# A change to a kernel

A Trainium2 kernel in raw Bass. Each change is traced through the code before it is run; then its result is given, and at the end why.

## The inputs

From the reference program:

~~~python
D_MODEL = 1024
BATCH = 1
SEQ = 512
DEPTH = 1
ATTN_GROUPS = ((128, 1), (512, 4), (2048, 16))
ATTN_HEADS_PER_GROUP = 8
ATTN_HEAD_DIM = 64
ATTN_BLOCK = 128
N_ATTN_HEADS = len(ATTN_GROUPS) * ATTN_HEADS_PER_GROUP
ATTN_QKV_WIDTH = 3 * N_ATTN_HEADS * ATTN_HEAD_DIM
ATTN_OUT = ATTN_HEADS_PER_GROUP * ATTN_HEAD_DIM
GLA_HEADS = 4
GLA_DK = D_MODEL // 2
GLA_DV = D_MODEL
GLA_HK = GLA_DK // GLA_HEADS
GLA_HV = GLA_DV // GLA_HEADS
GLA_GATE_RANK = 16
GLA_TAU = 16.0
GLA_CHUNK = 64
D_FF = 4 * D_MODEL
N_BRANCHES = 2
EPS = 1e-6
_IN_SIZES = (ATTN_QKV_WIDTH, GLA_DK, GLA_DK, GLA_DV, GLA_DV, GLA_GATE_RANK, N_BRANCHES * D_MODEL)
D_IN = sum(_IN_SIZES)
_IN_OFFSETS = tuple(int(v) for v in np.cumsum(_IN_SIZES)[:-1])
DEPTH_2 = 2
HEAD_DIM = 64
A_Q_HEADS = 8
A_KV_HEADS = 2
A_GROUP = A_Q_HEADS // A_KV_HEADS
A_WINDOW = 128
A_BLOCK = 128
B_HEADS = 8
GRID_W = 64
NA_KH = 8
NA_KW = 16
RET_HEADS = 8
RET_DK = D_MODEL // RET_HEADS
RET_DV = 2 * D_MODEL // RET_HEADS
def setup_inputs(seed=0):
    out = dict(first_inputs(seed))
    for name, value in second_inputs(seed + 1).items():
        if name != "x":
            out[name + "_2"] = value
    return out
def setup_inputs(seed=0):
    import zlib
    import numpy as np
    out = dict(_drawn_inputs(seed))
    spreads = {}
    factors = {'norm1_g': 2.944,
     'attn_q_norm_g': 8.0,
     'attn_k_norm_g': 8.0,
     'gla_gate_bias': 3.038,
     'gla_out_norm_g': 6.776,
     'branch_gate_bias': 3.499,
     'norm2_g': 2.709,
     'attn_norm_e_2': 8.0,
     'q_norm_a_2': 8.0,
     'k_norm_a_2': 8.0,
     'sink_a_2': 4.782,
     'q_norm_b_2': 8.0,
     'k_norm_b_2': 8.0,
     'rpb_b_2': 38.458,
     'ret_norm_o_2': 4.055,
     'ret_gn_o_2': 27.605,
     'mlp_norm_2': 2.72}
    for name, (base, spread) in spreads.items():
        noise = np.random.default_rng([zlib.crc32(name.encode()), seed]).standard_normal(out[name].shape)
        drawn = base * np.exp(spread * noise) if base else spread * noise
        out[name] = __import__('jax').numpy.asarray(drawn.astype(out[name].dtype))
    for name, factor in factors.items():
        out[name] = (out[name] * factor).astype(out[name].dtype)
    return out
~~~

## The kernel

This version passes the check below. Parts that the changes do not touch are left out, as marked.

~~~python
from contextlib import ExitStack
import concourse.bass as bass
from concourse import mybir
F32 = mybir.dt.float32
F32R = mybir.dt.float32r
ALU = mybir.AluOpType
ACT = mybir.ActivationFunctionType
AX = mybir.AxisListType
P = 128
SEQ = 512
D = 1024
KD = D // P
NT = SEQ // P
# ... lines 14 to 17 left out
NEG = -1.0e30
E = 64
# ... lines 20 to 39 left out
    def up(self):
        self.n += 1
        return self.n + self.loop
# ... lines 43 to 125 left out
    even = [("att", "even", i) for i in range(32 + 3)]
# ... lines 127 to 152 left out
def build(nc, a, out, units, steps):
    with ExitStack() as ctx:
# ... lines 155 to 169 left out
        ones = sb("ones", [P, P])
# ... lines 171 to 183 left out
        psum = ctx.enter_context(nc.psum_tensor("psum", [P, 8, 512], F32))
        MB = psum[:, 7, :]
# ... lines 186 to 190 left out
        hi_done, lo_done = sem("hi_done"), sem("lo_done")
        unit_done, evacuated, posted = sem("unit_done"), sem("evacuated"), sem("posted")
        x_in, vec_in = [sem(f"x_in{i}") for i in range(KD)], sem("vec_in")
        const_done, vec_ready = sem("const_done"), sem("vec_ready")
        dve_step, act_step = sem("dve_step"), sem("act_step")
        norm_sq, norm_sum, norm_total, norm_rstd = sem("norm_sq"), sem("norm_sum"), sem("norm_total"), sem("norm_rstd")
# ... lines 197 to 201 left out
        NORMS = [("l1", "norm1_g", 0), ("ff0", "norm2_g", 0), ("l2", "attn_norm_e_2", 0), ("ff1", "mlp_norm_2", 0),
                 ("l3", "ret_norm_o_2", 0), ("ff2", "mlp_norm_2", KD)]
        ORDER = {n[0]: i for i, n in enumerate(NORMS)}
# ... lines 205 to 212 left out
        XB = psum[:, 6, :]
# ... lines 214 to 293 left out
        sinks, sinks_neg = place(8), place(8)
# ... lines 295 to 297 left out
        att_qk, att_sm, att_max, att_exp = sem("att_qk"), sem("att_sm"), sem("att_max"), sem("att_exp")
        att_norm, att_t, att_copy, att_pv = sem("att_norm"), sem("att_t"), sem("att_copy"), sem("att_pv")
        att_hi, att_lo, att_part = sem("att_hi"), sem("att_lo"), sem("att_part")
        items = []
        run_at = {}
# ... lines 303 to 325 left out
        def windowed(p):
            for n in range(NT):
                lo, hi = max(n - 1, 0), min(n + 2, NT)
                kv = p // 2
                items.append(dict(
                    run="even", kind="win", p=p, n=n, width=(hi - lo) * P, at=0, q=e_q[:, p, P * n:P * n + P],
                    k=[(e_k if kv == i else e_k2)[HALF[i], P * lo:P * hi] for i in range(2)],
                    bias=win_bias[:, :, P * (lo - n + 1):P * (hi - n + 1)],
                    blocks=[(slice(0, P), [e_v[:, b, E * kv:E * kv + E]] * 2) for b in range(lo, hi)],
                    unit=max(UNIT_OF["turn", "w_in_e_2", 0, VA], UNIT_OF["head", "w_in_e_2", 0, QA + P * p])))
        def neighbours(p):
            for n in range(NT):
                lo, hi = max(P * n - 64, 0), min(P * n + 192, SEQ)
                bias = near_first if n == 0 else near_last if n == NT - 1 else near_bias
                rows = [slice(64, P) if n == 0 else slice(0, P), slice(0, 64) if n == NT - 1 else slice(0, P)]
                v = n_v[p % 2]
                items.append(dict(
                    run="even", kind="near", p=p, n=n, width=hi - lo, at=64 if n == 0 else 0,
                    q=n_q[p % 2][:, P * n:P * n + P], k=[n_k[p % 2][HALF[i], lo:hi] for i in range(2)],
                    bias=bias[:, 2 * p:2 * p + 2, :],
                    blocks=[(rows[b], [v[rows[b], (n + b) % NT, E * i:E * i + E] for i in range(2)]) for b in range(2)],
                    unit=UNIT_OF["turn", "w_in_e_2", 0, VB + P * p]))
        run_at["even"] = len(items)
# ... lines 349 to 351 left out
        run_n = {r: sum(it["run"] == r for it in items) for r in run_at}
        for it in items:
            it["ps"], it["pts"] = (e_p, e_pt) if it["run"] != "dil" else (d_p, d_pt)
        def done_items(kind, pairs):
            return max(i for i, it in enumerate(items) if it["kind"] == kind and it["p"] < pairs) + 1
        def probabilities(g):
            it = items[g]
            p = it["ps"][g % len(it["ps"])]
            return p[:, :, it["at"]:it["at"] + it["width"]]
        def turned_p(g):
            it = items[g]
            return it["pts"][g % len(it["pts"])]
        def head_out(g, operand):
            it, src = items[g], MB[:, 0:P]
            p, n = it["p"], it["n"]
            if it["kind"] == "win":
                return operand[:, p, P * n:P * n + P], src
            if it["kind"] == "dil":
                return (operand[:, p, P * n:P * n + P].rearrange("p (i j) -> p j i", j=4),
                        src.rearrange("p (j i) -> p j i", j=4))
            o = operand[:, 4 + p, :].rearrange("p (r c) -> p c r", r=8)[:, 16 * n:16 * n + 16, :]
            return o, src.rearrange("p (c r) -> p c r", r=8)
# ... lines 374 to 387 left out
        FFNORMS = [ORDER[f"ff{i}"] for i in range(3)]
# ... lines 389 to 428 left out
        first_operand, second_operand = (hhi, hlo), (uhi, ulo)
# ... lines 430 to 438 left out
        def _(sp):
            def load(u):
                kt = units[u][4]
                if u >= 4:
                    sp.wait_ge(hi_done, u - 3)
                    sp.wait_ge(lo_done, u - 3)
                    if u - 4 in PAIRS:
                        sp.wait_ge(w_sums, 4 * pair_of(u - 4) + 4)
                src = a["packed"][u]
# ... lines 448 to 474 left out
        def _(pool):
            count = Count()
            def done(ins):
                ins.then_inc(const_done, 1)
                pool.wait_ge(const_done, count.up())
# ... lines 480 to 496 left out
            for j in range(4):
# ... lines 498 to 501 left out
                v = d_bias[r, P:2 * P]
                done(pool.affine_select(out=v, in_=v, compare_op=ALU.is_ge, fill=NEG, base=j, pattern=[[-1, P]],
                                        channel_multiplier=4))
                v = d_bias[r, 256:512].rearrange("p (g l) -> p g l", g=2)[:, :, 96:128]
                done(pool.affine_select(out=v, in_=v, compare_op=ALU.is_ge, fill=NEG, base=0, pattern=[[0, 2], [-1, 32]],
                                        channel_multiplier=1))
            pool.sem_inc(mask_ready, 1)
            def normalise(run):
                for g in range(run_at[run], run_at[run] + run_n[run]):
                    p, c = probabilities(g), cols[:, g % 4, :]
                    pool.wait_ge(att_part, g + 1)
                    part = c[:, 6:8].rearrange("p (i k) -> p i k", k=1).to_broadcast([P, 2, items[g]["width"]])
                    pool.tensor_tensor(p, p, part, ALU.mult).then_inc(att_norm, 1)
            done(pool.memset(g_mask[:, :, :], 0.0))
            for i, m in enumerate(HALVINGS[2:]):
                v = g_mask[:, i, :].rearrange("p (b h w) -> p b h w", h=2, w=m)[:, :, 1, :]
                done(pool.memset(v, 1.0))
# ... lines 519 to 522 left out
                    done(pool.affine_select(out=r, in_=r, compare_op=ALU.is_ge, fill=0.0, base=m - 1,
                                            pattern=[[2 * m, 16 // m], [0, m]], channel_multiplier=-1))
            for j in range(4):
                r = g_mask[32 * j:32 * j + 32, 5, :]
                done(pool.affine_select(out=r, in_=r, compare_op=ALU.not_equal, fill=1.0, base=0,
                                        pattern=[[-1, 32]], channel_multiplier=1))
            pool.sem_inc(g_mask_ready, 1)
            normalise("dil")
            pool.wait_ge(att_lo, done_items("dil", 4))
            done(pool.memset(g_pa[0:32, :], 1.0))
            pool.sem_inc(pa_ones, 1)
            pool.wait_ge(posted, last_up(0) + 1)
            done(pool.iota(win_dist, pattern=[[1, 3 * P]], base=-P, channel_multiplier=-1,
                           allow_small_or_imprecise_dtypes=True))
            pool.sem_inc(dist_pool, 1)
# ... lines 538 to 542 left out
            def within(out, src, w0, low):
                n = out.shape[2] // 8
                for h in range(0, HEADS, 2):
                    o, i = [v[:, h:h + 2, :].rearrange("p h (w r) -> p h w r", r=8) for v in (out, src)]
                    done(pool.affine_select(out=o, in_=i, compare_op=ALU.is_ge, fill=NEG,
                                            base=8 * w0 + 7 if low else 120 - 8 * w0,
                                            pattern=[[0, 2], [8 if low else -8, n], [0, 8]], channel_multiplier=-1 if low else 1))
            pool.wait_ge(rpb_in, 16)
            within(near_first, near_bias[:, :, 64:256], 8, True)
            within(near_first[:, :, 128:192], near_first[:, :, 128:192], 24, False)
            within(near_last, near_bias[:, :, 0:192], 0, False)
            within(near_last[:, :, 0:64], near_last[:, :, 0:64], 0, True)
            within(near_bias, near_bias, 0, True)
            within(near_bias, near_bias, 0, False)
            pool.sem_inc(near_masked, 1)
            normalise("even")
            def add_squares(n):
                for k in range(KD):
                    pool.wait_ge(norm_sq, KD * n + k + 1)
                    if k == 0:
                        pool.tensor_copy(squares, tmp[:, 0, :]).then_inc(norm_sum, 1)
                    else:
                        pool.wait_ge(norm_sum, KD * n + k)
                        pool.tensor_tensor(squares, squares, tmp[:, k % 2, :], ALU.add).then_inc(norm_sum, 1)
            add_squares(ORDER["ff1"])
# ... lines 568 to 574 left out
            add_squares(ORDER["ff2"])
        @block.scalar
        def _(act):
            chain = Count()
# ... lines 579 to 586 left out
            def continue_with(u):
# ... lines 588 to 591 left out
                if kind == "head":
                    act.wait_ge(head_sum, HEADU[u] + 1)
                    nc.scalar.activation(t, XB, ACT.Ln, bias=eps, scale=1.0 / 64).then_inc(act_step, 1)
                    act.wait_ge(act_step, chain.up())
                    nc.scalar.activation(t, t, ACT.Exp, scale=-0.5).then_inc(head_rstd, 1)
                if kind in GATES:
                    if kind == "silu":
                        nc.scalar.activation(t, s, ACT.Abs).then_inc(gate_abs, 1)
                    else:
# ... lines 601 to 603 left out
                        nc.scalar.activation(s, s, ACT.Relu, scale=-1.0, bias=b).then_inc(gate_abs, 1)
                    act.wait_ge(gate_abs, GATEU[u] + 1)
                    nc.scalar.activation(t, t, ACT.Exp, scale=-1.0).then_inc(act_step, 1)
                    act.wait_ge(act_step, chain.up())
                    nc.scalar.activation(t, t, ACT.Ln, bias=1.0).then_inc(gate_ln, 1)
                if kind == "up":
                    nc.scalar.activation(t, s, ACT.Square).then_inc(act_step, 1)
                    act.wait_ge(act_step, chain.up())
                    nc.scalar.copy(first_operand[0][:, which, :], t).then_inc(up_hi, 1)
# ... lines 613 to 617 left out
            def gate(u):
                t = tmp[:, u % 2, :]
                act.wait_ge(gate_log, GATEU[u] + 1)
                nc.scalar.activation(t, t, ACT.Exp, scale=1.0 if units[u][0] == "silu" else -1.0).then_inc(gate_exp, 1)
            def ret(h, part):
                if part == 0:
# ... lines 624 to 629 left out
                    nc.scalar.activation(r_kb, kt[:, 1:4, :], ACT.Copy, scale=r_z[:, 8 + h:9 + h]).then_inc(ret_kz, 1)
                if part == 3:
# ... lines 632 to 636 left out
                    if h != WHOLE:
# ... lines 638 to 640 left out
                        nc.scalar.copy(square_sum(first_operand, h)[0], r_sq[:, 0, :]).then_inc(ret_sq_hi, 1)
                if part == 4:
                    act.wait_ge(ret_var, h + 1)
                    nc.scalar.activation(r_rstd, MB, ACT.Ln, bias=const[:, 1:2], scale=1.0 / (2 * P)).then_inc(act_step, 1)
                    act.wait_ge(act_step, chain.up())
                    nc.scalar.activation(r_rstd, r_rstd, ACT.Exp, scale=-0.5).then_inc(ret_rstd, 1)
            def rates_load():
                act.wait_ge(norm_lo, KD * (ORDER["ff1"] + 1))
                for i, rate in enumerate(("decay_fwd_o_2", "decay_bwd_o_2")):
                    act.dma_start(r_lg[:, 8 * i:8 * i + 8], a[rate].partition_broadcast(P)).then_inc(rate_in, 16)
            def rates(i):
                if i == 0:
                    act.wait_ge(rate_in, 32)
                    nc.scalar.activation(r_lt, r_lg, ACT.Abs).then_inc(act_step, 1)
                    act.wait_ge(act_step, chain.up())
                    nc.scalar.activation(r_lt, r_lt, ACT.Exp, scale=-1.0).then_inc(act_step, 1)
                    act.wait_ge(act_step, chain.up())
                    nc.scalar.activation(r_lt, r_lt, ACT.Ln, bias=1.0).then_inc(rate_ready, 1)
# ... lines 659 to 664 left out
            def copy_turned(g):
                it, pt = items[g], turned_p(g)
# ... lines 667 to 669 left out
                if it["kind"] == "dil" and it["w1"] < P:
                    w0, w1 = it["w0"], it["w1"]
                    nc.scalar.copy(pt[:, :, 0:w0], psum[:, 4:6, 0:w0])
                    nc.scalar.copy(pt[0:w1, :, 256:512], psum[0:w1, 4:6, 256:512]).then_inc(att_copy, 1)
                else:
                    w = {"dil": SEQ, "near": 256, "win": it["width"]}[it["kind"]]
                    nc.scalar.copy(pt[:, :, 0:w], psum[:, 4:6, 0:w]).then_inc(att_copy, 1)
            def exponentials(g):
                it, p, c = items[g], probabilities(g), cols[:, g % 4, :]
                act.wait_ge(att_max, g + 1)
                for i in range(2):
                    if it["kind"] == "win":
                        h = 2 * it["p"] + i
                        nc.scalar.activation(c[:, 4 + i:5 + i], sinks[:, h:h + 1], ACT.Exp, bias=c[:, i:i + 1])
                    ins = nc.scalar.activation(p[:, i, :], p[:, i, :], ACT.Exp, bias=c[:, i:i + 1],
                                               accum_out=c[:, 2 + i:3 + i])
                ins.then_inc(att_exp, 1)
            def head_hi(g):
                act.wait_ge(att_pv, g + 1)
                o, src = head_out(g, (second_operand if items[g]["kind"] == "dil" else first_operand)[0])
                nc.scalar.copy(o, src).then_inc(att_hi, 1)
            def att(run, s, k=None):
                at, count = run_at[run], run_n[run]
                if run == "dil":
# ... lines 694 to 699 left out
                    if k == 1 and s == count:
                        act.wait_ge(att_lo, at + count)
# ... lines 702 to 720 left out
            def lg(t):
# ... lines 722 to 724 left out
                act.wait_ge(act_step, chain.up())
                nc.scalar.activation(l, l, ACT.Exp, scale=-1.0).then_inc(act_step, 1)
                act.wait_ge(act_step, chain.up())
                nc.scalar.activation(l, l, ACT.Ln, bias=1.0).then_inc(lg_ln, 1)
            def gla(h, part):
                b = g_bs[:, h, :]
                def decayed(n):
                    act.wait_ge(gl_d, 8 * h + n + 1)
                    z = g_z[n % 4] if n < 7 else g_kb
                    nc.scalar.activation(z, z, ACT.Exp, scale=1.0 / 16).then_inc(gl_e, 1)
                for n in {-1: (0, 1), 0: (2,), 1: (3,), 3: (4,), 4: (5,), 5: (6,)}.get(part, ()):
                    decayed(n)
                if part == 7:
                    act.wait_ge(gl_level, GL * h + 4)
                    nc.scalar.activation(g_qb, b, ACT.Exp, scale=1.0 / 16)
                    nc.scalar.activation(g_last, b.rearrange("p (c t) -> p c t", c=NT)[:, :, P - 1], ACT.Exp,
                                         scale=1.0 / 16).then_inc(gl_e, 1)
# ... lines 742 to 751 left out
                if part == 12:
# ... lines 753 to 755 left out
                    nc.scalar.activation(g_rstd, MB, ACT.Ln, bias=eps, scale=1.0 / (2 * P)).then_inc(act_step, 1)
                    act.wait_ge(act_step, chain.up())
                    nc.scalar.activation(g_rstd, g_rstd, ACT.Exp, scale=-0.5).then_inc(gl_rstd, 1)
# ... lines 759 to 934 left out
        def _(dve):
# ... lines 936 to 1091 left out
            def rates(i):
                if i == 0:
# ... lines 1094 to 1097 left out
                    dve.wait_ge(dve_step, chain.up())
                    dve.tensor_scalar(r_lt, r_lg, -1.0, None, ALU.mult).then_inc(dve_step, 1)
                    dve.wait_ge(dve_step, chain.up())
# ... lines 1101 to 1107 left out
                if i == 2:
                    for h in range(HEADS):
                        ins = dve.tensor_scalar(r_tab[:, h, :], r_dist, r_lt[:, 8 + h:9 + h], None, ALU.mult)
                    ins.then_inc(dve_step, 1)
                    dve.wait_ge(dve_step, chain.up())
                if i == 3:
                    for h in range(HEADS):
                        ins = dve.scalar_tensor_tensor(out=r_tab[:, h, :], in0=r_dist, scalar=r_lg[:, h:h + 1],
                                                       in1=r_tab[:, h, :], op0=ALU.mult, op1=ALU.min)
                    ins.then_inc(ret_exp, 1)
            def ret(h, part):
# ... lines 1119 to 1131 left out
                if part == 1:
                    updates = [psum[:, b, 2 * P * i:2 * P * i + 2 * P] for b in (2, 3, 7) for i in range(2)]
                    for n, (which, src, old) in enumerate(((0, 0, None), (1, 1, 0), (3, 2, None), (4, 3, 3), (2, 4, 1), (5, 5, 4))):
# ... lines 1135 to 1137 left out
                        if old is None:
                            dve.tensor_copy(new, updates[src]).then_inc(ret_state, 1)
                        else:
                            c = 16 + h + (8 if which > 2 else 0)
                            dve.wait_ge(ret_state, 6 * h + n)
                            dve.scalar_tensor_tensor(out=new, in0=r_s[:, old, :], scalar=r_z[:, c:c + 1], in1=updates[src],
                                                     op0=ALU.mult, op1=ALU.add).then_inc(ret_state, 1)
                if part == 3:
                    dve.wait_ge(ret_sq, 2 * h + 2)
                    dve.tensor_tensor(r_sq[:, 0, :], r_sq[:, 0, :], r_sq[:, 1, :], ALU.add).then_inc(ret_total, 1)
# ... lines 1148 to 1151 left out
                if part in (4, 5):
# ... lines 1153 to 1156 left out
                    for i in (part - 4,):
# ... lines 1158 to 1163 left out
                        dve.wait_ge(dve_step, chain.up())
                        dve.tensor_copy(hhi[:, j, :], y).then_inc(dve_step, 1)
                        dve.wait_ge(dve_step, chain.up())
                        dve.tensor_tensor(hlo[:, j, :], y, hhi[:, j, :].bitcast(F32), ALU.subtract).then_inc(ret_out, 1)
            def softmax(g):
                it, p, c = items[g], probabilities(g), cols[:, g % 4, :]
                if it["kind"] == "win" and it["n"] == 0:
                    if it["p"] == 0:
                        dve.wait_ge(dist_pool, 2)
                    for i in range(2):
                        ins = dve.tensor_scalar(win_bias[:, i, :], win_dist, -2.0 ** -(2 * it["p"] + i + 1), None, ALU.mult)
                    ins.then_inc(dve_step, 1)
                    dve.wait_ge(dve_step, chain.up())
# ... lines 1177 to 1183 left out
                if it["kind"] == "dil":
                    w0, w1 = it["w0"], it["w1"]
                    own = d_bias[:, 256 - w0:256].rearrange("p (i k) -> p i k", i=1).to_broadcast([P, 2, w0])
                    dve.tensor_tensor(p[:, :, 0:w0], psum[:, 2:4, 0:w0], own, ALU.add)
                    o, src = [v.rearrange("p i (g l) -> p i g l", g=2) for v in
                              (p[:, :, w0:w0 + 2 * w1], psum[:, 2:4, w0:w0 + 2 * w1])]
                    later = d_bias[:, 256:512].rearrange("p (i g l) -> p i g l", i=1, g=2)[:, :, :, P - w1:P]
                    ins = dve.tensor_tensor(o, src, later.to_broadcast([P, 2, 2, w1]), ALU.add)
                else:
                    ins = dve.tensor_tensor(p, psum[:, 2:4, 0:it["width"]], it["bias"], ALU.add)
                ins.then_inc(att_sm, 1)
                dve.wait_ge(att_sm, g + 1)
                if it["kind"] != "win":
                    dve.tensor_reduce(c[:, 0:2], p, AX.X, ALU.max, negate=True).then_inc(att_max, 1)
                else:
                    dve.tensor_reduce(c[:, 0:2], p, AX.X, ALU.max, negate=True).then_inc(dve_step, 1)
                    dve.wait_ge(dve_step, chain.up())
                    h = 2 * it["p"]
                    dve.tensor_tensor(c[:, 0:2], c[:, 0:2], sinks_neg[:, h:h + 2], ALU.min).then_inc(att_max, 1)
            def normalise(g):
                it, p, c = items[g], probabilities(g), cols[:, g % 4, :]
                dve.wait_ge(att_exp, g + 1)
                den = c[:, 2:4]
                if it["kind"] == "win":
                    dve.tensor_tensor(c[:, 4:6], den, c[:, 4:6], ALU.add).then_inc(dve_step, 1)
                    dve.wait_ge(dve_step, chain.up())
                    den = c[:, 4:6]
                dve.reciprocal(c[:, 6:8], den).then_inc(att_part, 1)
            def head_lo(g):
                dve.wait_ge(att_hi, g + 1)
                hi, lo = second_operand if items[g]["kind"] == "dil" else first_operand
                o, src = head_out(g, lo)
                top, _ = head_out(g, hi)
                dve.tensor_tensor(o, src, top.bitcast(F32), ALU.subtract).then_inc(att_lo, 1)
            def att(run, s, k=None):
                at, count = run_at[run], run_n[run]
                if run == "dil":
# ... lines 1221 to 1225 left out
                if k != "late":
                    if 0 <= s - 1 < count:
                        normalise(at + s - 1)
# ... lines 1229 to 1235 left out
            def mask():
                dve.wait_ge(mask_sums, 1)
                dve.memset(d_bias[:, 0:384], 0.0)
                ins = dve.tensor_scalar(d_bias[:, 384:512], psum[:, 2, 0:P], -NEG, NEG, ALU.mult, ALU.add)
                ins.then_inc(mask_copied, 1)
# ... lines 1241 to 1251 left out
            def sums(h):
                dve.wait_ge(lg_min, h + 1)
                for c in range(NT):
                    s = slice(P * c, P * c + P)
                    ins = dve.tensor_tensor_scan(g_bs[:, h, s], ones[:, :], g_z[h][:, s], 0.0, ALU.mult, ALU.add)
                ins.then_inc(lg_done, 1)
            def gla(h, part):
# ... lines 1259 to 1298 left out
                if part == 5:
# ... lines 1300 to 1302 left out
                    else:
                        dve.memset(g_a, 0.0).then_inc(dve_step, 1)
                        dve.wait_ge(dve_step, chain.up())
# ... lines 1306 to 1621 left out
        def _(pe):
# ... lines 1623 to 1628 left out
            def products(u, n0, n1, hi, lo):
                kt = units[u][4]
                g = bank(u)
                for n in range(n0, n1):
                    k, part = divmod(n, 3)
                    if u in norm_before and part == 0:
                        pe.wait_ge(norm_lo, KD * norm_before[u] + k + 1)
                    if u in heads_before and part == 0:
                        pe.wait_ge(att_lo, done_items(heads_before[u], k + 1))
                    if u in outputs_before and part == 0:
                        pe.wait_ge(ret_out, outputs_before[u] + k + 1)
                    if u == gla_branch0 and part == 0:
                        pe.wait_ge(gl_out, k + 1)
                    if u == mix0 and part == 0:
                        pe.wait_ge(posted, gla_branch0 + k + 1)
                    w, v = ((whi, hi), (whi, lo), (wlo, hi))[part]
                    mm = pe.matmul(g, w[:, u % 4, k, :], v[:, k, :], start=n == 0, stop=n == 3 * kt - 1)
                if n1 == 3 * kt:
                    mm.then_inc(unit_done, 1)
            def begin(u):
                pe.wait_ge(lo_done, u + 1)
# ... lines 1650 to 1654 left out
            def shared_bank(u):
# ... lines 1656 to 1661 left out
                if units[u][0] == "turn":
# ... lines 1663 to 1665 left out
                    for t in range(NT):
                        src = classes[:, t, :] if by_class else stage[:, u % 2, P * t:P * t + P]
                        mm = pe.transpose(XB[:, P * t:P * t + P], src, ident[:, :])
                    mm.then_inc(turned, 1)
# ... lines 1670 to 1677 left out
            def ret(h, part):
                q, k, v = r_q[h % 2], r_k[h % 2], r_v[h % 2]
                if part == 0:
# ... lines 1681 to 1683 left out
                    for c in range(NT):
                        t = slice(P * c, P * c + P)
                        mm = pe.matmul(psum[:, 2, t], k[:, t], q[:, t], start=True, stop=True)
                    mm.then_inc(ret_qk, 1)
                    for c in range(NT):
                        mm = pe.transpose(psum[:, 3, P * c:P * c + P], k[:, P * c:P * c + P], ident[:, :])
                    mm.then_inc(ret_kt, 1)
                if part == 1:
# ... lines 1692 to 1695 left out
                    else:
                        pe.wait_ge(norm_rstd, ORDER["l3"] + 1)
                    for b, pair in ((2, ((r_kf, 0), (r_kf, 1))), (3, ((r_kb, 3), (r_kb, 2))), (7, ((r_kf, 2), (r_kb, 1)))):
                        for i, (kz, c) in enumerate(pair):
                            mm = pe.matmul(psum[:, b, 2 * P * i:2 * P * i + 2 * P], kz[:, c if kz is r_kf else c - 1, :], v[:, c, :],
                                           start=True, stop=True)
                        mm.then_inc(ret_upd, 1)
# ... lines 1703 to 1708 left out
                if part == 2:
# ... lines 1710 to 1714 left out
                    for n in range(3):
                        for i in range(2):
                            mm = pe.matmul(psum[:, 4 + i, P * n:P * n + P], r_s[:, 5 - n, P * i:P * i + P], r_qb[:, n, :],
                                           start=False, stop=n == 2)
                    mm.then_inc(ret_pv, 1)
                if part == 4:
                    if h == WHOLE:
                        pe.wait_ge(ret_total, h + 1)
                        pe.matmul(MB, ones[:, :], r_sq[:, 0, :], start=True, stop=True).then_inc(ret_var, 1)
                        return
                    hi, lo = square_sum(first_operand, h)
                    pe.wait_ge(ret_sq_lo, RETU[h] + 1)
                    pe.matmul(MB, ones_r[:, :], hi, start=True, stop=False)
                    pe.matmul(MB, ones_r[:, :], lo, start=False, stop=True).then_inc(ret_var, 1)
            def scores(g):
                it = items[g]
                pe.wait_ge(posted, it["unit"] + 1)
                if g == run_at[it["run"]]:
                    if g:
                        pe.wait_ge(att_lo, g)
                    else:
                        pe.wait_ge(mask_copied, 1)
                else:
                    pe.wait_ge(att_sm, g)
                if it["kind"] == "dil":
                    n, w0, w1 = it["n"], it["w0"], it["w1"]
                    for j in range(4):
                        for i, r in enumerate(HALF):
                            pe.matmul(psum[32 * j:32 * j + 32, 2 + i, 0:w0], it["q"][r, 0, j, 32 * n:32 * n + 32],
                                      it["k"][r, 0, P * it["lo"]:P * it["lo"] + w0], start=True, stop=True)
                    for c in range(2):
                        for j in range(4):
                            for i, r in enumerate(HALF):
                                mm = pe.matmul(psum[32 * j:32 * j + 32, 2 + i, w0 + w1 * c:w0 + w1 * c + w1],
                                               it["q"][r, 1 + c, j, 32 * n:32 * n + 32], it["k"][r, 1 + c, P * j:P * j + w1],
                                               start=True, stop=True)
                else:
                    for i, r in enumerate(HALF):
                        mm = pe.matmul(psum[:, 2 + i, 0:it["width"]], it["q"][r], it["k"][i], start=True, stop=True)
                mm.then_inc(att_qk, 1)
            def turn(g):
                it = items[g]
# ... lines 1757 to 1760 left out
                for i in range(2):
                    if it["kind"] == "near":
                        pe.transpose(psum[:, 4 + i, 0:P], p[:, i, 0:P], ident[:, :])
                        n = it["at"] + it["width"] - P
                        mm = pe.transpose(psum[0:n, 4 + i, P:2 * P], p[:, i, P:P + n], ident[:, :])
                        continue
                    w0 = it["w0"] if it["kind"] == "dil" else it["width"]
                    for b in range(w0 // P):
                        mm = pe.transpose(psum[:, 4 + i, P * b:P * b + P], p[:, i, P * b:P * b + P], ident[:, :])
                    if it["kind"] == "dil":
                        w1 = it["w1"]
                        for c in range(2):
                            mm = pe.transpose(psum[0:w1, 4 + i, 256 + P * c:256 + P * c + P],
                                              p[:, i, w0 + w1 * c:w0 + w1 * c + w1], ident[:, :])
                mm.then_inc(att_t, 1)
            def use(g):
                it, pt = items[g], turned_p(g)
                pe.wait_ge(att_copy, g + 1)
                if g:
                    pe.wait_ge(att_lo, g)
                if it["kind"] == "dil":
                    lo, w0, w1, v = it["lo"], it["w0"], it["w1"], it["v"]
                    for b in range(w0 // P):
                        for i, r in enumerate(HALF):
                            pe.matmul(MB[r, 0:P], v[:, lo + b, 0, E * i:E * i + E], pt[:, i, P * b:P * b + P],
                                      start=b == 0, stop=False)
                    for c in range(2):
                        for j in range(4):
                            o = 256 + P * c + 32 * j
                            for i, r in enumerate(HALF):
                                mm = pe.matmul(MB[r, 32 * j:32 * j + 32], v[0:w1, j, 1 + c, E * i:E * i + E],
                                               pt[0:w1, i, o:o + 32], start=False, stop=c == 1 and j == 3)
                else:
                    blocks = it["blocks"]
                    for b, (rows, v) in enumerate(blocks):
                        for i, r in enumerate(HALF):
                            mm = pe.matmul(MB[r, 0:P], v[i], pt[rows, i, P * b:P * b + P],
                                           start=b == 0, stop=b == len(blocks) - 1)
                mm.then_inc(att_pv, 1)
            def att(run, s, k=None):
                at, count = run_at[run], run_n[run]
                if run == "dil":
                    if k == 0:
                        scores(at + s)
# ... lines 1805 to 1818 left out
            def lg(t):
                if t == 0:
                    pe.wait_ge(parts_ready, 2)
                    pe.wait_ge(att_lo, done_items("dil", 4))
                pe.matmul(psum[:, 2 + t, :], up_parts[0:81, P * t:P * t + P], pa_parts[0:81, :], start=True, stop=True).then_inc(lg_pe, 1)
            def gla(h, part):
                q, k, v, r = g_head[h % 2]
                def level(n):
# ... lines 1827 to 1831 left out
                    if n == 0:
                        for c in range(NT):
                            mm = pe.matmul(psum[0:64, 3, 64 * c:64 * c + 64], ke[:, P * c:P * c + 64],
                                           qe[:, P * c + 64:P * c + P], start=True, stop=True)
                    elif n == 1:
                        for c in range(NT):
                            for j in range(2):
                                o = P * c + 64 * j
                                mm = pe.matmul(psum[64 * j:64 * j + 32, 3, 256 + 32 * c:288 + 32 * c], ke[:, o:o + 32],
                                               qe[:, o + 32:o + 64], start=True, stop=True)
                    else:
                        i = n - 2
                        for c in range(NT):
                            for j in range(4):
                                o = P * c + 32 * j
                                at_ = P * (i % 4) + 32 * c
                                mm = pe.matmul(psum[32 * j:32 * j + 32, 4 + i // 4, at_:at_ + 32], ke[:, o:o + 32],
                                               qe[:, o:o + 32], start=True, stop=True)
                    mm.then_inc(gl_level, 1)
# ... lines 1851 to 1861 left out
                if part == 9:
                    pe.wait_ge(gl_f, 9 * h + 9)
                    pe.wait_ge(gl_a, 2 * h + 1)
                    for c in range(NT):
                        mm = pe.transpose(psum[:, 3, P * c:P * c + P], g_kb[:, P * c:P * c + P], ident[:, :])
                    mm.then_inc(gl_kt_pe, 1)
                if part == 10:
# ... lines 1869 to 1874 left out
                    for c in range(NT):
                        for i in range(2):
                            mm = pe.matmul(psum[:, 4 + i, P * c:P * c + P], v[:, c, P * i:P * i + P], g_a[:, c, :],
                                           start=c == 0, stop=False)
                    for c in range(1, NT):
                        pe.wait_ge(gl_state, 3 * h + c)
                        for i in range(2):
                            mm = pe.matmul(psum[:, 4 + i, P * c:P * c + P], g_states[c][:, P * i:P * i + P],
                                           g_qb[:, P * c:P * c + P], start=False, stop=c == NT - 1)
                    mm.then_inc(gl_pv, 1)
                if part == 12:
# ... lines 1886 to 1888 left out
                    pe.matmul(MB, ones_r[:, :], lo, start=False, stop=True).then_inc(gl_sum, 1)
# ... lines 1890 to 1903 left out
            def static(name):
# ... lines 1905 to 1908 left out
                for u, prev, parts in steps[name][OPENING if name == "l1" else 0:]:
# ... lines 1910 to 1930 left out
                    if u == steps[name][1][0] and ORDER[name] in SPLIT_NORMS:
                        between = [("norm", ORDER[name])] + between
                    n = len(between) + 1
                    for i, part in enumerate(between):
                        if u is not None:
                            products(u, mark(i, n, total, lead, both), mark(i + 1, n, total, lead, both), *operand)
                        PARTS[part[0]](*part[1:])
                    if u is not None:
                        products(u, mark(n - 1, n, total, lead, both), total, *operand)
                    if u == steps[name][0][0] and ORDER[name] not in SPLIT_NORMS:
                        norm(ORDER[name])
            def opening():
                begin(0)
                products(0, 0, 24, *first_operand)
                begin(1)
                products(1, 0, 12, *first_operand)
                mask()
                products(1, 12, 24, *first_operand)
                norm(0)
                pe.wait_ge(lo_done, 3)
                products(2, 0, 24, *first_operand)
                shared_bank(0)
                begin(3)
                products(3, 0, 24, *first_operand)
                shared_bank(1)
                begin(4)
                products(4, 0, 12, *first_operand)
                shared_bank(2)
                products(4, 12, 24, *first_operand)
            def norm(n):
                if n in SPLIT_NORMS:
                    pe.wait_ge(norm_sum_lo, SPLIT_NORMS[n] + 1)
                    pe.matmul(MB, ones_r[:, :], first_operand[0][:, KD - 1, :], start=True, stop=False)
                    pe.matmul(MB, ones_r[:, :], first_operand[1][:, KD - 1, :], start=False, stop=True).then_inc(norm_total, 1)
                    return
                pe.wait_ge(norm_sum, KD * (n + 1))
                pe.matmul(MB, ones[:, :], squares, start=True, stop=True).then_inc(norm_total, 1)
            B11, B12, B21, B22, T1, T3, T2, T4 = range(8)
            def block_product(u, order, weight, h, at):
                q = pair_of(u)
                for k in range(4):
# ... lines 1972 to 1979 left out
                    mm = pe.matmul(g, low, hi, start=False, stop=k == 3)
                mm.then_inc(product, 1)
            def upper_pair(u):
                q = pair_of(u)
                pe.wait_ge(lo_done, u + 1)
# ... lines 1985 to 1993 left out
                pe.wait_ge(lo_done, u + 2)
# ... lines 1995 to 2004 left out
            def fall(u, b):
                e = units[u][5]
                pe.wait_ge(lo_done, u + 1)
# ... lines 2008 to 2011 left out
                for half in range(2):
                    g = psum[:, fall_bank(u) + half, :]
                    for k in range(4):
                        hi, lo = [v[:, row + k, :] for v in first_operand]
# ... lines 2016 to 2018 left out
                        mm = pe.matmul(g, low, hi, start=False, stop=k == 3)
                    mm.then_inc(unit_done if half else first_row, 1)
            def ff(i):
                b, n = steps[f"ff{i}"], ORDER[f"ff{i}"]
                for u in range(b, b + 64):
                    if units[u][0] == "up":
                        begin(u)
                        for k in range(KD):
                            if u == b + 1 and k == 3:
                                norm(n)
                            products(u, 3 * k, 3 * k + 3, *normed(n))
                    elif units[u][0] == "fall":
                        fall(u, b)
                    elif PAIRS[u] % 2 == 0:
                        upper_pair(u)
            pe.wait_ge(const_done, CONSTS)
            for n, (name, _, _) in enumerate(NORMS):
                if name.startswith("ff"):
                    ff(int(name[2]))
                else:
                    static(name)
def kernel(**inputs):
# ... lines 2041 to 2044 left out
    data = {n: _np.asarray(v) for n, v in inputs.items()}
    packed = _np.zeros((len(units), P, KD * P), _np.float32)
    flat = {n: data[n].reshape(-1, data[n].shape[-1]) for n in WEIGHTS}
    for u, (kind, name, row, col, kt, j) in enumerate(units):
# ... lines 2049 to 2058 left out
    laid_out = {n: v for n, v in data.items() if n not in WEIGHTS and n not in VEC and n not in HEADVEC and n != "x"}
# ... lines 2060 to 2078 left out
~~~

## The check

Each version is built for the chip and then run in the instruction-level simulator with its race detector on. The run must end, and the outputs must be finite and agree with the reference within bounds. A version can fail by a data race, a semaphore race, a deadlock, NaN or inf, wrong values, a read of memory that it has not written, or a refusal by the build. The simulator fills memory that was never written with NaN and refuses most reads of bytes that still belong to an earlier tile. The race detector takes semaphore waits and drains, with what follows from them, as order. Queue order serves between TensorE's matmuls and transposes, except in the row-tile case below; on another engine it does not order a compute instruction's write after an earlier compute instruction's read, whatever the distance. It also counts as data races, when nothing orders them, two engines on one PSUM bank and 32-partition quadrant, reads included; two matmuls from different row tiles of one tiling mode into one bank and quadrant; and two Pool instructions in which different Q7 cores both read or both write the same 16 partitions, the cores being counted from each operand's start partition. A wait on an engine's compute instruction covers its earlier compute instructions. Most reads of SBUF or PSUM bytes last written under another tensor's name are refused, padding included.

## Change 1, to the kernel above

~~~diff
--- before.py
+++ after.py
@@ -361,8 +361,11 @@
         def turned_p(g):
             it = items[g]
             return it["pts"][g % len(it["pts"])]
+        def out_bank(g):
+            at_ = P * (g % 2) if items[g]["run"] == "even" else 0
+            return MB[:, at_:at_ + P]
         def head_out(g, operand):
-            it, src = items[g], MB[:, 0:P]
+            it, src = items[g], out_bank(g)
             p, n = it["p"], it["n"]
             if it["kind"] == "win":
                 return operand[:, p, P * n:P * n + P], src
@@ -1776,7 +1779,9 @@
             def use(g):
                 it, pt = items[g], turned_p(g)
                 pe.wait_ge(att_copy, g + 1)
-                if g:
+                if it["run"] == "even" and g > run_at["even"]:
+                    pe.wait_ge(att_lo, g - 1)
+                elif g:
                     pe.wait_ge(att_lo, g)
                 if it["kind"] == "dil":
                     lo, w0, w1, v = it["lo"], it["w0"], it["w1"], it["v"]
@@ -1794,7 +1799,7 @@
                     blocks = it["blocks"]
                     for b, (rows, v) in enumerate(blocks):
                         for i, r in enumerate(HALF):
-                            mm = pe.matmul(MB[r, 0:P], v[i], pt[rows, i, P * b:P * b + P],
+                            mm = pe.matmul(out_bank(g)[r, :], v[i], pt[rows, i, P * b:P * b + P],
                                            start=b == 0, stop=b == len(blocks) - 1)
                 mm.then_inc(att_pv, 1)
             def att(run, s, k=None):
~~~

### Trace

1. The diff, hunk by hunk.
 - `out_bank(g)` is new: for `run == "even"` it returns `MB[:, 0:128]` for even g and `MB[:, 128:256]` for odd g; otherwise columns 0:128. `MB = psum[:, 7, :]`.
 - `head_out` takes its source from `out_bank(g)`, so the ACT and DVE reads in `head_hi` and `head_lo` move with it.
 - `use(g)` waits for `att_lo >= g - 1` instead of `g` for every even-run item except the first.
 - The non-dilated matmuls of `use` write `out_bank(g)[r, :]`.

2. Are the new columns legal and consistent? MB has 512 fp32 columns, which is 2 KiB. Columns 0:128 are bytes 0 to 511 and columns 128:256 are bytes 512 to 1023, still inside bank 7. `out_bank(g)[r, :]` is 64 partitions by 128 columns, as `MB[r, 0:P]` was. The near form rearranges 128 columns as `(c r)` with r=8, giving 16 by 8, unchanged. Writer and readers use the same g, so the parity agrees. The dilated branch keeps `MB[r, ...]` at column 0, and `out_bank` returns column 0 for it. This closes.

3. Does `start=True` in one half harm the other? The Trainium skill's PSUM page says a first matmul clears the written bits of the whole 2 KiB bank on the quadrants it writes, not the data. Item g-1 ended its groups with `b == len(blocks) - 1` before PE reached item g, and matmuls complete in program order on PE. The old sums remain readable, and g opens its own columns afresh. Values are not lost by the bits.

4. Waits by hand, with R = `run_at["even"]`. Trip g=R: `elif g` gives `att_lo >= R`, so all earlier heads are out. Trip g=R+1: `att_lo >= R`, already met, so nothing about item R's evacuation is awaited. A middle trip g=R+10: `att_lo >= R+9` means `head_lo(R+8)` is done. The last, g=R+31: `head_lo(R+29)` is done. In each case column reuse is safe, since g-2 owned the same half, but from g=R+1 on the reads of g-1 are not covered by this wait.

5. What do the reads of g-1 touch? `head_hi(g-1)` is `nc.scalar.copy(o, src)` and `head_lo(g-1)` is `dve.tensor_tensor(o, src, top..., ALU.subtract)`, both over all 128 partitions of bank 7. `use(g)` writes bank 7 on partitions 0:64 and 64:128. The columns differ, but bank and quadrants are the same. The PSUM page says the conflict is by bank and quadrant, not address, disjoint columns included; the check counts it as a data race.

6. Does another chain order `head_lo(g-1)` before `use(g)`? The remaining wait is `att_copy >= g + 1`, from `copy_turned(g)`. Its operands come through PE `turn(g)`, Pool `tensor_tensor(p, p, part, ...)` with `att_norm`, and `dve.reciprocal(...).then_inc(att_part, 1)` in `normalise(g)`. That would cover `head_lo(g-1)` if DVE issued it before `normalise(g)`, or if a left-out wait names `att_lo`. DVE's printed `att` runs `normalise(at + s - 1)`, so `normalise(g)` is in trip s=g+1. The list `range(32 + 3)` reaches s=34, so 31 = s-3 is a stage of the last item. That suggests the head stage is at lag three: `head_lo(g-1)` in trip g+2, after `normalise(g)`. The exact lines (1229 to 1235 on DVE, 702 to 720 on ACT, 1805 to 1818 on PE) are left out.

7. Could `att_lo >= g` come indirectly from `scores`? It waits for `att_sm >= g` except at a run's first item; `att_sm` comes from `softmax`, which is issued at an earlier stage than the head. No printed line supplies that order. `head_lo(g-1)` waits for `att_hi >= g`, itself from ACT after `att_pv >= g`, so it starts once `use(g-1)` ends. PE's `use(g)` can then follow as soon as its copy is ready.

8. TensorE row tiles across items. For near items, n=3 ends with `rows` 0:64 and the next pair's n=0 begins with 64:128, both into bank 7. The removed `att_lo >= g` separated these through the head reads. Now only left-out order could separate them. This is a second candidate of the same kind, less certain.

9. Deadlock? The only changed wait is weaker and no increment is removed, so no new cycle arises. No new tensor is allocated, and each half is written by `use` before `att_pv` releases its readers. No unwritten read follows.

10. Weighing. The parity split protects the bytes but not the bank. The first exposed pair is `use(R+1)` against item R's head read in DVE's `head_lo`, in bank 7 on all four quadrants. The removed wait was the printed line that kept them apart. The forecast is a data race by PSUM bank conflict; the residual doubt is an order in the left-out stage lines.

Verdict before the run: it fails with a data race (chance of passing: 8 in 100).

### Result

The version failed with a data race.

~~~text
PsumBankConflict: PSUM bank conflict (core 0): DVE READ(psum) and the earlier PE WRITE(psum) both use PSUM bank 7, partitions 0-31, and nothing orders them: the earlier instruction is PE instruction #5987 and engine DVE is only synchronized with PE instructions through #5968.
Prior Instruction I-16678 :  PE Matmult out=[dt.float32@psum_set+3712:[[4096, 64], [1, 128]]] in=[dt.float32@arena_set+16256:[[17000, 128], [1, 128]], dt.float32@arena_set+3328:[[17000, 128], [1, 64]]] start_tensor_calc=False stop_tensor_calc=True tile_size=(128, 64) tile_position=(0, 0) 
Current Instruction I-7285 : DVE TensorTensor wait:S[att_hi]>=17 out=[dt.float32r@hlo_set:[[4096, 128], [1, 128]]] in=[dt.float32@psum_set+3584:[[4096, 128], [1, 128]], dt.float32@hhi_set:[[4096, 128], [1, 128]]] op=AluOpType.subtract  update:S[att_lo]++1
~~~

## Why change 1 failed

Another version passed the same check. Against the failing version (the hunks that bear on the fault; 8 others are left out):

~~~diff
--- before.py
+++ after.py
@@ -361,11 +361,8 @@
         def turned_p(g):
             it = items[g]
             return it["pts"][g % len(it["pts"])]
-        def out_bank(g):
-            at_ = P * (g % 2) if items[g]["run"] == "even" else 0
-            return MB[:, at_:at_ + P]
         def head_out(g, operand):
-            it, src = items[g], out_bank(g)
+            it, src = items[g], MB[:, 0:P]
             p, n = it["p"], it["n"]
             if it["kind"] == "win":
                 return operand[:, p, P * n:P * n + P], src
@@ -1779,9 +1781,7 @@
             def use(g):
                 it, pt = items[g], turned_p(g)
                 pe.wait_ge(att_copy, g + 1)
-                if it["run"] == "even" and g > run_at["even"]:
-                    pe.wait_ge(att_lo, g - 1)
-                elif g:
+                if g:
                     pe.wait_ge(att_lo, g)
                 if it["kind"] == "dil":
                     lo, w0, w1, v = it["lo"], it["w0"], it["w1"], it["v"]
@@ -1799,7 +1799,7 @@
                     blocks = it["blocks"]
                     for b, (rows, v) in enumerate(blocks):
                         for i, r in enumerate(HALF):
-                            mm = pe.matmul(out_bank(g)[r, :], v[i], pt[rows, i, P * b:P * b + P],
+                            mm = pe.matmul(MB[r, 0:P], v[i], pt[rows, i, P * b:P * b + P],
                                            start=b == 0, stop=b == len(blocks) - 1)
                 mm.then_inc(att_pv, 1)
             def att(run, s, k=None):
~~~

The reported read is `head_lo(16)`: it waits for `att_hi>=17` and reads `psum_set+3584`, columns 0:128 of bank 7. The write starts at 3712 = 3584 + 128, the odd half, so it is likely the last block of `use(17)`. Item 16 is likely the first even item: its output is `hlo` at offset 0, as for window pair 0, n 0.

With 16 as `run_at["even"]`, `use(17)` waits for `att_lo >= 16`. That covers items 0 to 15; `head_lo(16)` supplies the 17th increment. PE may therefore write while DVE reads. The message says DVE is synchronized with PE only through #5968, and the write is #5987.

The deciding rule, in the check and the PSUM page, goes by bank and 32-partition quadrant. Disjoint columns do not help.

In the passing version `pe.wait_ge(att_lo, g)` returns, so `use(17)` needs 17 increments and follows that read. This cures the conflict; returning to `MB[:, 0:P]` merely drops the split. The original kernel had the same wait. A chip run of this version is not run, but the PSUM page measures TensorE writes against VectorE reads at disjoint columns as `PSUM_COLLISION` with wrong reads, so overlap would harm a chip.

The trace in hindsight. Steps 4 and 5 decided it: the weakened wait misses item g-1, and both halves share bank 7. No conclusion in them is found false, though step 4's reason that g-2 owned the same half holds only from g=R+2: the items before R are dilated and use columns 0:128, and the reuse at R and R+1 is safe because `att_lo >= R` covers them. Step 6 rested on left-out stage lines and inferred a lag of three from `range(32 + 3)`. The result settles its main doubt: no hidden order joins this read and write. It does not prove the lag. Step 8's row-tile candidate between near items also rested on left-out order and is not settled by the message; the passing version restores `att_lo >= g`, which separates those items.

To carry over. When a PSUM buffer is split into column halves so that a wait can be loosened, check whether the halves share a bank and quadrant: if they do, the write and the other half's reads on another engine must still be ordered.
